# A change to a kernel

A Trainium2 kernel in raw Bass for eight cores. Each change is traced through the code before it is run; then its result is given, and at the end why.

## The inputs

From the reference program:

~~~python
D_MODEL = 1024
BATCH = 32
SEQ = 2048
DEPTH = 1
HEAD_DIM = 64
N_HEADS = D_MODEL // HEAD_DIM
N_HEADS_NA = N_HEADS // 2
N_HEADS_DIL = N_HEADS - N_HEADS_NA
GRID_W = 64
NA_ROWS_MAX = 8
NA_COLS = 16
DIL_PAIRS = ((128, 1), (512, 4), (2048, 16))
ROPE_THETA = 10000.0
N_GROUPS = 4
EXPERTS_PER_GROUP = 8
N_EXPERTS = N_GROUPS * EXPERTS_PER_GROUP
TOP_K_IN_GROUP = 2
D_EXPERT = 512
PLE_DIM = 256
EPS = 1e-6
NEG = -1e30
kernel_name = "hybrid_na_dilated_hiermoe_encoder"
def setup_inputs(seed: int = 0) -> dict:
    key = jax.random.key(seed)
    ks = jax.random.split(key, 23)
    f32 = jnp.float32
    D = D_MODEL
    na_w = N_HEADS_NA * HEAD_DIM
    dil_w = N_HEADS_DIL * HEAD_DIM
    def nrm(k, shape, sc):
        return sc * jax.random.normal(k, shape, f32)
    def gain(k, shape):
        return 1.0 + 0.05 * jax.random.normal(k, shape, f32)
    return {
        "x": nrm(ks[0], (BATCH, SEQ, D), 1.0),
        "p": nrm(ks[1], (DEPTH, BATCH, SEQ, PLE_DIM), 1.0),
        "g_attn": gain(ks[2], (DEPTH, D)),
        "w_qkv": nrm(ks[3], (DEPTH, D, 3 * D), D ** -0.5),
        "q_norm_na": gain(ks[4], (DEPTH, HEAD_DIM)),
        "k_norm_na": gain(ks[5], (DEPTH, HEAD_DIM)),
        "rpb_na": nrm(ks[6], (DEPTH, N_HEADS_NA, 2 * NA_ROWS_MAX - 1, 2 * NA_COLS - 1), 0.5),
        "q_norm_dil": gain(ks[7], (DEPTH, HEAD_DIM)),
        "k_norm_dil": gain(ks[8], (DEPTH, HEAD_DIM)),
        "g_out_na": gain(ks[9], (DEPTH, na_w)),
        "g_out_dil": gain(ks[10], (DEPTH, dil_w)),
        "w_o": nrm(ks[11], (DEPTH, D, D), D ** -0.5),
        "g_ffn": gain(ks[12], (DEPTH, D)),
        "w_router_group": nrm(ks[13], (DEPTH, D, N_GROUPS), D ** -0.5),
        "b_router_group": nrm(ks[14], (DEPTH, N_GROUPS), 0.01),
        "w_router_expert": nrm(ks[15], (DEPTH, N_GROUPS, D, EXPERTS_PER_GROUP), D ** -0.5),
        "b_router_expert": nrm(ks[16], (DEPTH, N_GROUPS, EXPERTS_PER_GROUP), 0.01),
        "w_exp_gate": nrm(ks[17], (DEPTH, N_EXPERTS, D, D_EXPERT), D ** -0.5),
        "w_exp_up": nrm(ks[18], (DEPTH, N_EXPERTS, D, D_EXPERT), D ** -0.5),
        "w_exp_down": nrm(ks[19], (DEPTH, N_EXPERTS, D_EXPERT, D), D_EXPERT ** -0.5),
        "g_ple": gain(ks[20], (DEPTH, D)),
        "w_ple_gate": nrm(ks[21], (DEPTH, D, D), D ** -0.5),
        "w_ple_proj": nrm(ks[22], (DEPTH, PLE_DIM, D), PLE_DIM ** -0.5),
    }
~~~

## The kernel

This version passes the check below. Parts that the changes do not touch are left out, as marked.

~~~python
import contextlib
import heapq
import numpy as np
import concourse.bass as bass
import concourse.mybir as mybir
from concourse.bass_utils import run_bass_kernel_spmd
F32 = mybir.dt.float32
BF16 = mybir.dt.bfloat16
U8 = mybir.dt.uint8
U32 = mybir.dt.uint32
ALU = mybir.AluOpType
AF = mybir.ActivationFunctionType
AX = mybir.AxisListType
S = 2048
D = 1024
NCORES = 8
EPS = 1e-6
NE = 32
# ... lines 19 to 38 left out
        self.alloc = alloc
# ... lines 40 to 58 left out
        self.count = 0
# ... lines 60 to 63 left out
        self.buf = Buf(name, excl=True)
        self.buf.tile = self
# ... lines 66 to 74 left out
        self.psall = psall
# ... lines 76 to 86 left out
class Op:
    __slots__ = ("alts", "deps", "is_dma", "dsem", "nbytes", "prio", "idx", "eng", "fns", "start", "fin", "need_inc",
                 "sem", "val", "succ", "nd", "ts", "te", "first_of", "last_of", "ready", "know", "grp")
# ... lines 90 to 106 left out
class Prog:
    ENGS = ("pe", "act", "dve", "pool", "sp")
    def __init__(self, nc):
        self.nc = nc
        self.E = {"pe": nc.tensor, "act": nc.scalar, "dve": nc.vector, "pool": nc.gpsimd, "sp": nc.sync}
# ... lines 112 to 195 left out
    def schedule(self, rate=285e3, lat=1.9):
# ... lines 197 to 219 left out
        left = len(ops)
# ... lines 221 to 233 left out
        while left:
# ... lines 235 to 274 left out
            for a in o.alts:
                ready[a[0]].remove(o)
                if a[0] == e:
                    al = a
# ... lines 279 to 305 left out
    def emit(self, stack, final):
# ... lines 307 to 329 left out
        for e in self.ENGS:
            for k in range(ep[e] + 1):
                handles[(e, k)] = stack.enter_context(nc.semaphore(f"s_{e}_{k}"))
        for s in self.dsems:
            if s.count:
                s.handle = stack.enter_context(nc.semaphore(f"d_{s.name}"))
# ... lines 336 to 368 left out
        for s in final:
            if s.count:
                self.E["sp"].wait_ge(s.handle, s.count)
        self.nwait = nwait
class Arena:
# ... lines 374 to 376 left out
        self.P = P
        self.top = 0
        self.peak = 0
    def alloc(self, shape, dtype, name="", bufs=1):
        isz = 2 if dtype == BF16 else 4
        n = int(np.prod(shape))
        size = (n * isz + 31) // 32 * 32
        off = self.top
        self.top += size
        self.peak = max(self.peak, self.top)
        assert self.top <= self.n, f"SBUF arena overflow at {name}: {self.top} > {self.n}"
        ap = self.t[:, off:off + n * isz].bitcast(dtype)
        if len(shape) == 2:
            ap = ap.rearrange("p (a b) -> p a b", a=shape[0])
        elif len(shape) == 3:
            ap = ap.rearrange("p (a b c) -> p a b c", a=shape[0], b=shape[1])
        al = self.P.alloc_reg(name, off, off + size)
        if bufs == 1:
            return ap, Buf(name, al)
        return ap, [Buf(f"{name}{i}", al) for i in range(bufs)]
# ... lines 397 to 430 left out
def _na_bias(rpb):
# ... lines 432 to 436 left out
    for R in range(4):
        kind = _na_kind(R)
        for blks, n, ms in _na_groups(R):
            vals = np.empty((8, 128, n), np.float32)
            for (I, J, r0, nr, c0, nc_, off) in blks:
# ... lines 442 to 446 left out
                ci = np.clip(kc - c + 15, 0, 30)
# ... lines 448 to 499 left out
def _rope_tables():
    half = 32
    inv = np.float32(10000.0) ** (-(np.arange(half, dtype=np.float32) / np.float32(half)))
    ang = np.arange(S, dtype=np.float32)[:, None] * inv[None, :].astype(np.float32)
# ... lines 504 to 507 left out
def _ck_layout():
    o = 0
    for n, w in (("ident", 128), ("wr", 288), ("brow", 36), ("gA", 8), ("gO", 8), ("gP", 8), ("gF", 8), ("m01", 1),
                 ("m2", 1), ("mneg", 1), ("pcol", 1), ("mhalf", 1), ("desc4", 4), ("desc32", 32), ("iota", NV), ("iotab", 128)):
# ... lines 512 to 515 left out
_CT = {"G4": (0, 512), "sel": (512, 64), "perm": (576, 128), "tri": (704, 128)}
_CT_N = 832
def _const_tables(inp):
# ... lines 519 to 525 left out
    wcat = np.concatenate([f("w_router_group")[0]] + [f("w_router_expert")[0][g] for g in range(4)], axis=1)
# ... lines 527 to 536 left out
    put("pcol", p[:, None])
    put("mhalf", -0.5)
    put("desc4", 4 - np.arange(4)[None, :])
    put("desc32", 32 - np.arange(32)[None, :])
    put("iota", np.arange(NV)[None, :])
    put("iotab", np.arange(128)[None, :])
    ct = np.zeros((128, _CT_N), np.float32)
    for gi, (qn, kn) in enumerate((("q_norm_na", "k_norm_na"), ("q_norm_dil", "k_norm_dil"))):
        for t, n in enumerate((qn, kn)):
            g = f(n).reshape(64)
            for h in range(2):
                for st in range(3):
                    rows = p[row == 4 * st + 2 * t + h]
                    c0 = (2 * gi + t) * 128 + 64 * h
                    ct[rows[:, None], c0 + np.arange(64)[None, :]] = g[None, :]
    for t in range(2):
        for h in range(2):
            for st in range(3):
                ct[64 * h:64 * h + 64, 512 + 32 * t + 4 * st + 2 * t + h] = 1.0
# ... lines 556 to 562 left out
def build_program(nseq=4, NT=7):
    nc = bass.Bass("TRN2", target_bir_lowering=False)
    def din(name, shape):
        return nc.dram_tensor(name, list(shape), F32, kind="ExternalInput").ap()
    def dscr(name, shape, dt):
        return nc.dram_tensor(name, list(shape), dt).ap()
    NCK = 16 * nseq
    NTOK = S * nseq
    x = din("x", [nseq, S, D])
    pin = din("p", [nseq, S, 256])
    w_qkv = din("w_qkv", [D, 3 * D])
    w_o = din("w_o", [D, D])
    w_eg = din("w_eg", [NE, D, 512])
    w_eu = din("w_eu", [NE, D, 512])
    w_ed = din("w_ed", [NE, 512, D])
    w_pg = din("w_pg", [D, D])
    w_pp = din("w_pp", [256, D])
    g_ffn = din("g_ffn", [1, D])
    c_keep = din("c_keep", [128, _CK_N])
    c_tmp = din("c_tmp", [128, _CT_N])
    c_bias = din("c_bias", [4, 128, _NA_TOT])
    c_mask = din("c_mask", [128, _MK_TOT])
    c_cos = din("c_cos", [128, S])
    c_sin = din("c_sin", [128, S])
    out = nc.dram_tensor("out", [nseq, S, D], F32, kind="ExternalOutput").ap()
    wqk_d = dscr("wqk_d", [8, 128, 2048], BF16)
    wv_d = dscr("wv_d", [128, 8, D], BF16)
    wo_d = dscr("wo_d", [128, 8, D], BF16)
    wpg_d = dscr("wpg_d", [128, 8, D], BF16)
    eb_d = dscr("eb_d", [4, 128, _NA_TOT], BF16)
    vna_d = [dscr(f"vna_d{i}", [S, 768], BF16) for i in range(2)]
    vdl_d = [dscr(f"vdl_d{i}", [4, S, 192], BF16) for i in range(2)]
    x1_d = dscr("x1_d", [NTOK, D], F32)
    h2_d = dscr("h2_d", [NTOK, D], BF16)
    NYR = NE * MR + NT * 128
    tab_d = dscr("tab_d", [128 * NV, 1], U32)
    y_d = dscr("y_d", [NYR, D], F32)
    wx_d = [dscr(f"wx_d{i}", [NE * 128, 4096], BF16) for i in range(3)]
    P = Prog(nc)
    P.tiles = []
    stack = contextlib.ExitStack()
# ... lines 604 to 609 stand in the diff
    def ptile(pool, name=""):
        t = pool.tile(name)
        P.tiles.append(t)
        return t
    DP = "dve"
    FS, FO = 70.0, 0.0
    def d_act(n, small=0.15):
        return small + 0.00084 * n
    def d_dve(n, slow=False):
        return 0.14 + (0.00107 if slow else 0.00055) * n
    def d_pool(n):
        return 0.12 + 0.0021 * n
    def pe(fns, dur, r, w, prio=None):
        return P.op([("pe", dur, fns)], r, w, prio=prio)
    def V(tile, lo=0, hi=None, pat=None, bf=False, rows=None, **kw):
        def f():
            a = tile.ap()
            if bf:
                a = a.bitcast(BF16)
            a = a[:, lo:hi] if rows is None else a[rows, lo:hi]
            return a.rearrange(pat, **kw) if pat else a
        return f
    def trs(t, src, n, idn, bf):
        def one(k):
            o = V(t, k * 128, (k + 1) * 128, bf=bf)
            return lambda e: e.transpose(o(), src(k), idn)
        return [one(k) for k in range(n)]
    def mm(o, l, rh, st, sp):
        return lambda e: e.matmul(o() if callable(o) else o, lhsT=l, rhs=rh, start=st, stop=sp, skip_group_check=True)
    def act(o, i, func, r, w, n, prio=None, **kw):
        return P.op([("act", d_act(n), [lambda e: e.activation(out=R_(o), in_=R_(i), func=func, **kw)])], r, w,
# ... lines 641 to 643 left out
    def tt(o, a, b, opx, r, w, n, slow=True, eng="dve", prio=None):
        f = [lambda e: e.tensor_tensor(out=R_(o), in0=R_(a), in1=R_(b), op=opx)]
        alts = []
        if "dve" in eng:
            alts.append(("dve", d_dve(n, slow), f))
        if "pool" in eng:
            alts.append(("pool", d_pool(n), f))
        return P.op(alts, r, w, prio=prio)
    def square(o, a, r, w, n):
        return P.op([("dve", d_dve(n), [lambda e: e.tensor_tensor(out=o, in0=a, in1=a, op=ALU.mult)]),
                     ("act", d_act(n), [lambda e: e.activation(out=o, in_=a, func=AF.Square)])], r, w)
    def ts(o, a, s1, s2, op0, op1, r, w, n, slow=True, eng="dve", prio=None):
        if s2 is None:
            f = [lambda e: e.tensor_scalar(out=R_(o), in0=R_(a), scalar1=s1, scalar2=None, op0=op0)]
        else:
            f = [lambda e: e.tensor_scalar(out=R_(o), in0=R_(a), scalar1=s1, scalar2=s2, op0=op0, op1=op1)]
        alts = []
        if "dve" in eng:
            alts.append(("dve", d_dve(n, slow), f))
        if "pool" in eng:
            alts.append(("pool", 0.12 + 0.001 * n, f))
        return P.op(alts, r, w, prio=prio)
    def stt(o, a, sc, b, op0, op1, r, w, n, prio=None):
        return P.op([("dve", 0.14 + 0.00118 * n, [lambda e: e.scalar_tensor_tensor(
            out=R_(o), in0=R_(a), scalar=sc, in1=R_(b), op0=op0, op1=op1)])], r, w, prio=prio)
    def cp(o, i, r, w, n, eng="act dve", slow=True, prio=None):
        alts = []
        if "dve" in eng:
            alts.append(("dve", d_dve(n, slow), [lambda e: e.tensor_copy(out=R_(o), in_=R_(i))]))
        if "act" in eng:
            alts.append(("act", d_act(n), [lambda e: e.copy(out=R_(o), in_=R_(i))]))
        if "pool" in eng:
            alts.append(("pool", 0.12 + 0.001 * n, [lambda e: e.tensor_copy(out=R_(o), in_=R_(i))]))
        return P.op(alts, r, w, prio=prio)
    def red(o, i, opx, r, w, n, prio=None):
        return P.op([("dve", d_dve(n, True), [lambda e: e.tensor_reduce(out=R_(o), in_=R_(i), axis=AX.X, op=opx)])],
                    r, w, prio=prio)
    def recip(o, i, r, w, n, prio=None):
        return P.op([("dve", 0.07 + 0.0066 * n, [lambda e: e.reciprocal(out=R_(o), in_=R_(i))])], r, w, prio=prio)
    def gsem(b):
        if b.gsem is None:
            b.gsem = P.sem("g_" + b.name)
        return b.gsem
    def load(o, i, r, w, nbytes, eng="sp", prio=None, after=(), pw=()):
        b = (list(w) + list(pw))[0]
        if eng == "pool":
            lsem = gsem(b)
        else:
            if b.lsem is None:
                b.lsem = P.sem("l_" + b.name)
            lsem = b.lsem
        return P.op([(eng, 0.07 if eng == "sp" else 0.95, [lambda e: e.dma_start(out=o, in_=i)])], r, w, pw,
                    dma=lsem, nbytes=nbytes, prio=prio, after=after)
    def store(o, i, src, pw, nbytes, eng="sp", prio=None):
        if src.ssem is None:
            src.ssem = P.sem("s_" + src.name)
        return P.op([(eng, 0.07, [lambda e: e.dma_start(out=o, in_=i)])], [src], [], pw, dma=src.ssem, nbytes=nbytes,
                    prio=prio)
    def gather(o, src, ix, r, w, nbytes, prio=None):
        return P.op([("pool", 1.25, [lambda e: e.indirect_dma_start(
            out=o, out_offset=None, in_=src, in_offset=bass.IndirectOffsetOnAxis(ap=ix, axis=0))])], r, w,
            dma=gsem(w[0]), nbytes=nbytes, prio=prio)
    ck, bCK = ar.alloc([_CK_N], F32, "ck")
    def C(n):
        o, w = _CK[n]
        return ck[:, o:o + w]
    ident_f = C("ident")
    Wr = C("wr").rearrange("p (k j) -> p k j", j=36)
    ident_b, bIb = ar.alloc([128], BF16, "identb")
    perm_b, bPerm = ar.alloc([128], BF16, "permb")
    tri_b, bTri = ar.alloc([128], BF16, "trib")
    ones_b, bOnes = ar.alloc([128], BF16, "onesb")
    sel_b, bSel = ar.alloc([64], BF16, "selb")
# ... lines 717 to 724 stand in the diff
    Tix, bTix = ar.alloc([NV], U32, "tix")
    Ttl, bTtl = ar.alloc([NT], U32, "ttl")
    Wia, bWia = ar.alloc([NT], U32, "wia")
    six = [ar.alloc([NCK], U32, f"six{k}") for k in range(2)]
    rs_t = [[ar.alloc([16], F32, f"rs{i}_{j}") for j in range(2)] for i in range(2)]
    sm, bSm = ar.alloc([64], F32, "sm", bufs=16)
    persist = ar.top
    dW = {n: Buf(n) for n in [f"wqk{i}" for i in range(8)] + ["wv", "wo", "wpg", "h2d", "yd", "tab"]}
    for i in range(3):
        dW[f"wx{i}"] = Buf(f"wx{i}")
    bEBd = [Buf(f"ebd{i}") for i in range(4)]
    bX1d = [Buf(f"x1d{i}") for i in range(NCK)]
    xT, bXT = ar.alloc([8, S], BF16, "xT", bufs=16)
    oT_lo = ar.top
    oT = ar.t[:, oT_lo:oT_lo + 8 * S * 2].bitcast(BF16).rearrange("p (a b) -> p a b", a=8)
    bOT = []
    for i in range(8):
        bOT += ar.alloc([S], BF16, f"oT{i}", bufs=4)[1]
    csT, bCS = ar.alloc([2, S], BF16, "cs", bufs=2)
    mk, bMk = ar.alloc([_MK_TOT], BF16, "mask")
    wo_lo = ar.top
    EBk = [ar.alloc([2, _NA_LEN[k]], BF16, f"eb{k}") for k in range(3)]
    abr = ar.ring(2, [2, 512], BF16, "ab")
    assert ar.top <= wo_lo + 16384
    ar.top = wo_lo
    Wo = ar.t[:, wo_lo:wo_lo + 16384].bitcast(BF16).rearrange("p (a b) -> p a b", a=8)
    bWo = [ar.alloc([4, D], BF16, f"Wo{i}")[1] for i in range(2)]
    base_T = ar.top
# ... lines 753 to 755 left out
    QK[2] = ar.alloc([2, S], BF16, "QK2", bufs=8)
    lnr = ar.ring(1, [512], F32, "lnr")
    hir = ar.ring(1, [512], BF16, "hi")
    in_hi = ar.top
    QK[0] = ar.alloc([2, S], BF16, "QK0", bufs=8)
    QK[1] = ar.alloc([2, S], BF16, "QK1", bufs=8)
# ... lines 762 to 767 left out
    def vslot(i):
        v_lo = ar.top
# ... lines 770 to 774 left out
        ar.top = v_lo
        v1 = ar.alloc([16, 192], BF16, f"v1_{i}")
        v2 = ar.alloc([16, 192], BF16, f"v2_{i}")
        v3 = ar.alloc([16, 192], BF16, f"v3_{i}")
        Vreg[i] = (vn, vm, v1, v2, v3)
# ... lines 780 to 783 left out
    sqo = [ar.alloc([S], BF16, "sqo", bufs=4)]
    T_hi = ar.top
    ar.top = base_T
    xs = ar.ring(3, [D], F32, "xs")
    xb = ar.ring(2, [D], BF16, "xb")
    Wvn, bWvn = ar.alloc([8, 512], BF16, "wvn")
    vst = ar.ring(2, [4, 192], BF16, "vsn")
    assert ar.top <= in_hi, (ar.top, in_hi)
    ar.top = vlo[1]
    xr = ar.ring(4, [D], F32, "xr")
    x1T = ar.ring(2, [8, 128], F32, "x1T")
    h2 = ar.ring(2, [D], BF16, "h2")
    CUT = 10
    Lg, bL = ar.alloc([16, 36], F32, "Lg", bufs=2)
    assert ar.top <= T_hi, (ar.top, T_hi)
    ar.top = oT_lo + 4 * 4096
    def route_set(n):
        return dict(rsm=ar.alloc([24, n], F32, "rsm", bufs=24), Mb=ar.alloc([32 * n], BF16, "Mb"),
                    rt=ar.ring(5, [n, 32], F32, "rt"), t4=ar.alloc([n, 4], F32, "t4"),
                    tku=ar.alloc([n], U32, "tku"), ixs=[ar.alloc([n], U32, f"ixs{k}_{n}") for k in range(2)])
    RS = [route_set(16)]
    Lr, bLr = ar.alloc([16, 36], F32, "Lr")
    assert ar.top <= oT_lo + 32768
    ar.top = base_T
    RS += [route_set(CUT), route_set(16 - CUT)]
    assert ar.top <= in_hi, (ar.top, in_hi)
    ar.peak = max(ar.peak, T_hi)
    build_program.mem = (persist, base_T, in_hi, T_hi, ar.n)
    assert T_hi <= ar.n, (T_hi, ar.n)
    load(ck, c_keep, [], [bCK], 128 * 4 * _CK_N)
    load(gfb, g_ffn[0:1, :].to_broadcast([128, D]), [], [bGf], 128 * 4096)
    ar.top = oT_lo
    ctmp, bCt = ar.alloc([_CT_N], F32, "ctmp")
    load(ctmp, c_tmp, [], [bCt], 128 * 4 * _CT_N)
    cp(ident_b, ident_f, [bCK], [bIb], 128, "dve")
    cp(perm_b, ctmp[:, 576:704], [bCt], [bPerm], 128, "dve")
    cp(tri_b, ctmp[:, 704:832], [bCt], [bTri], 128, "dve")
    cp(sel_b, ctmp[:, 512:576], [bCt], [bSel], 64, "dve")
    P.op([("pool", 0.2, [lambda e: e.memset(ones_b, 1.0)])], [], [bOnes])
# ... lines 823 to 825 left out
    ts(tokf, C("iota")[:, 0:16], 128.0, C("pcol"), ALU.mult, ALU.add, [bCK], [bTokf], 16)
    G4 = ctmp[:, 0:512].rearrange("p (g f) -> p g f", g=4)
    for g in (0, 2):
        ts(G4[:, g, :], G4[:, g, :], 0.125, None, ALU.mult, None, [bCt], [bCt], 128)
    ghi, bGhi = ar.alloc([4, 128], BF16, "ghi")
    glo, bGlo = ar.alloc([4, 128], F32, "glo")
    cp(ghi, G4, [bCt], [bGhi], 512, "dve")
    tt(glo, G4, ghi, ALU.subtract, [bCt, bGhi], [bGlo], 512)
    ts(glo, glo, C("m2"), None, ALU.mult, None, [bGlo, bCK], [bGlo], 512)
    stt(bcs_b, ghi, C("m01"), glo, ALU.mult, ALU.add, [bGhi, bGlo, bCK], [bBcs], 512)
    tt(Wr, Wr, C("gF").unsqueeze(2).to_broadcast([128, 8, 36]), ALU.mult, [bCK], [bCK], 288)
    assert ar.top <= oT_lo + 2 * 4096
    ar.top = oT_lo + 2 * 4096
# ... lines 839 to 841 left out
    ar.top = oT_lo + 6 * 4096
# ... lines 843 to 845 left out
    assert ar.top <= oT_lo + 32768
    npc = [0]
    def prep_piece(src, col, gain, dst, bd, after=(), only=None, into=None, eng="dve"):
        i = npc[0] % 2 if only is None else only
# ... lines 850 to 852 left out
        load(a, src.rearrange("(k p) n -> p k n", p=128)[:, :, col:col + 128], [], [ba], 1 << 19, after=after)
        tt(b, a, C(gain).unsqueeze(2).to_broadcast([128, 8, 128]), ALU.mult, [ba, bCK], [bb], 1024,
           eng=eng)
        store(dst, b, bb, [bd], 1 << 18)
    def prep_qk(i, **kw):
        return [(lambda t: lambda after=(): prep_piece(
            w_qkv, 1024 * t + 128 * i, "gA", wqk_d[i].rearrange("p (t k c) -> p t k c", t=2, k=8)[:, t],
            dW[f"wqk{i}"], after, **kw))(t) for t in range(2)]
    def prep_sq(src, c0, gain, dst, bd, **kw):
        return [(lambda j: lambda after=(): prep_piece(
            src, c0 + 128 * j, gain, dst[:, :, 128 * j:128 * j + 128], bd, after, **kw))(j) for j in range(8)]
    def prep_eb(pair):
        st = 988
        n = _NA_TOT // st
        def job(q):
            def f(after=()):
                for q_, first in ((q - 1, False), (q, True)):
                    if not 0 <= q_ < n:
                        continue
                    a, b = q_ * st, (q_ + 1) * st
                    f, bf = est_[q_ % 2]
                    g, bg = esb_[q_ % 2]
                    if first:
                        load(f, c_bias[pair][:, a:b], [], [bf], 512 * st, after=after)
                    else:
                        act(g, f, AF.Exp, [bf], [bg], st)
                        store(eb_d[pair][:, a:b], g, bg, [bEBd[pair]], 256 * st)
# ... lines 880 to 890 left out
    def precast(n, after):
        for _ in range(n):
            if not pcq:
                return
            wi, e, src, kk = pcq.pop(0)
# ... lines 896 to 926 left out
        P.prio = 1000 * s
# ... lines 928 to 954 left out
        def f():
            v, bv = vsd[c % 2]
            t = ptile(pM, "v")
            pe([mm(V(t), xT[:, k, c * 128:(c + 1) * 128], Wvd[k // 4][0][:, k % 4, :], k == 0, k == 7)
                for k in range(8)], 1.73, [bXT[c], Wvd[0][1], Wvd[1][1]], [t.buf])
            vw = v.rearrange("p g (t f) -> p g t f", t=3)[:, :, 0::2, :]
            cp(vw, V(t, pat="p (g t f) -> p g t f", g=4, t=2), [t.buf], [bv], 512)
            store(vdl_d[s % 2][:, c * 128:(c + 1) * 128, :].rearrange("g t f -> t g f"), v, bv, [bVD], 265000)
# ... lines 963 to 966 left out
    def proj_steps(s, i):
# ... lines 968 to 976 left out
        def project(t, nb):
            def f():
                pt = ptile(pM, "pj")
                pe([mm(V(pt), w[:, t, k, :], xT[:, k, nb * 512:(nb + 1) * 512], k == 0, k == 7) for k in range(8)],
                   1.73, [bw] + bXT[4 * nb:4 * nb + 4], [pt.buf])
                src = V(pt)
                if na and t == 1:
                    dst, bd = natk(nb), bK[nb]
                    src = V(pt, pat="p (i J j) -> p i J j", i=8, J=4)
                elif na:
                    dst, bd = QT[:, nb * 512:(nb + 1) * 512], bQ[nb]
                elif t == 1:
                    dst, bd = KT[:, nb * 512:(nb + 1) * 512], bK[nb]
                else:
                    dst, bd = rawq[nb]
                raws[(t, nb)] = (dst, bd)
                cp(dst, src, [pt.buf], [bd], 512)
                q, bq = sqr[4 * t + nb]
                if na and t == 1:
                    qv = q.rearrange("p (i J j) -> p i J j", i=8, J=4)
                else:
                    qv = q
                square(qv, dst, [bd], [bq], 512)
# ... lines 1000 to 1014 left out
        def normed(t, nb):
            def f():
                hl, bhl = hlr[i % 2]
                dst, bd = raws[(t, nb)]
                pt = ptile(pM, "bc")
                pe([mm(V(pt), bcs_b[32 * nb:32 * nb + 32, 2 * (0 if na else 1) + t, :], hl[32 * nb:32 * nb + 32, :],
                       True, True)], 0.217, [bhl, bBcs], [pt.buf])
                if na:
                    src = V(pt)
                    if t == 1:
                        src = V(pt, pat="p (i J j) -> p i J j", i=8, J=4)
                    tt(dst, dst, src, ALU.mult, [bd, pt.buf], [bd], 512)
                    return
                m = 4 * t + nb
                ab, bab = abr[m % 2]
                tt(dst, dst, V(pt), ALU.mult, [bd, pt.buf], [bd], 512)
                cs = slice(nb * 512, (nb + 1) * 512)
                tt(ab, dst.unsqueeze(1).to_broadcast([128, 2, 512]), csT[:, :, cs], ALU.mult, [bd] + bCS, [bab], 1024,
                   slow=False, eng=DP)
                rp = ptile(pM, "rp")
                pe([mm(V(rp), ident_b, ab[:, 0, :], True, False), mm(V(rp), perm_b, ab[:, 1, :], False, True)], 0.434,
                   [bab, bIb, bPerm], [rp.buf])
                if t == 1:
                    cp(KT[:, cs], V(rp), [rp.buf], [bK[nb]], 512)
                else:
                    dq = QT.rearrange("p (c r a) -> p c r a", c=4, r=4)[:, :, :, 32 * nb:32 * nb + 32]
                    cp(dq, V(rp, pat="p (a r c) -> p c r a", r=4, c=4), [rp.buf], bQ, 512)
# ... lines 1042 to 1044 left out
    def v_load(s, i, bVN, bVD):
        vn, vm, v1, v2, v3 = Vreg[(i // 2) % 2 if i < 4 else i % 2]
# ... lines 1047 to 1049 left out
        else:
            src = vdl_d[s % 2][i - 4]
# ... lines 1052 to 1056 left out
    def attention(s, i, steps, bVN, bVD, pc):
# ... lines 1058 to 1061 left out
        vn, vm, v1, v2, v3 = Vreg[(i // 2) % 2 if i < 4 else i % 2]
# ... lines 1063 to 1065 left out
        for u in range(4):
# ... lines 1067 to 1123 left out
            for g, (bl, n, mask, bm, bqk_, bvv) in enumerate(groups):
                P.prio = prio + 25.0 * g / ng
                st = ptile(pS, "S")
                fns = []
# ... lines 1128 to 1153 left out
                fns = []
# ... lines 1155 to 1183 left out
        P.prio = 1000 * s + 100 * (i + 1) + 101
        t = ptile(pM, "go")
        fns = []
# ... lines 1187 to 1203 left out
    def out_proj(s, c0, c1):
        (rsa, brsa), (rsb, brsb) = rs_t[s % 2]
        for r in range(c0, c1):
# ... lines 1207 to 1211 left out
            for k0, rs, brs in ((0, rsa, brsa), (4, rsb, brsb)):
                t = ptile(pS, "wo")
                fns = []
# ... lines 1215 to 1245 left out
        P.prio = 1000 * s + 939
        cp(Lr, Lg, bL, [bLr], 576, "dve", slow=False)
    def routing(s, c0, c1, R, Lr, bLr):
# ... lines 1249 to 1254 left out
        def s1(i):
# ... lines 1256 to 1287 left out
        w1, bw1 = RT["w1"]
        w2, bw2 = RT["w2"]
# ... lines 1290 to 1326 left out
    def scatter(r, R, after=()):
        tku, bTku = R["tku"]
        for k in range(2):
            ix, bix = R["ixs"][k]
            P.op([("pool", 1.25, [(lambda ix, r: lambda e: e.indirect_dma_start(
                out=tab_d, out_offset=bass.IndirectOffsetOnAxis(ap=ix[:, r:r + 1], axis=0), in_=tku[:, r:r + 1],
                in_offset=None, bounds_check=bnd, oob_is_err=False))(ix, r)])], [bix, bTku], [],
# ... lines 1334 to 1348 left out
    def eb_load(i):
        for k in range(3):
            e_, be = EBk[k]
            load(e_.rearrange("p h q -> p (h q)"), eb_d[i][:, _NA_OFF[k]:_NA_OFF[k] + 2 * _NA_LEN[k]], [bEBd[i]], [be],
                 512 * _NA_LEN[k])
    for s in range(nseq):
        bVN, bVD = vbufs[s]
        if s == 0:
# ... lines 1357 to 1379 left out
            kw = dict(only=1, eng="pool")
# ... lines 1381 to 1384 left out
        P.prio = 1000 * s + 10
# ... lines 1386 to 1399 left out
        P.prio = 1000 * s + 20
# ... lines 1401 to 1449 left out
    P.prio = 1000 * nseq
    ar.top = persist
# ... lines 1452 to 1468 left out
    ar.peak = max(ar.peak, ar.top)
# ... lines 1470 to 1490 left out
    def expert(W, bW, rows, nt, ntile, orows):
# ... lines 1492 to 1509 left out
        for f in range(4):
            for b in range(nb):
                cs = slice(b * bl, (b + 1) * bl)
                t = ptile(pS, "gu")
                fns = [mm(V(t, 0, bl), wg[:, k, f * 128:(f + 1) * 128], hT[:, k, cs], k == 0, k == 7) for k in range(8)]
                fns += [mm(V(t, 512, 512 + bl), wu[:, k, f * 128:(f + 1) * 128], hT[:, k, cs], k == 0, k == 7)
                        for k in range(8)]
                a0, a1 = b * bl // 128, ((b + 1) * bl + 127) // 128
                pe(fns, 16 * max(0.056, 0.00042 * bl), bhT[a0:a1] + [bW[0], bW[1]], [t.buf])
                sg, bs = sl[nsl[0] % 3]
                nsl[0] += 1
                act(sg[:, 0:bl], V(t, 0, bl), AF.Silu, [t.buf], [bs], bl)
                tt(aT[:, f, cs], V(t, 512, 512 + bl), sg[:, 0:bl], ALU.mult, [t.buf, bs], [baT], bl)
        for a in range(ntile):
# ... lines 1524 to 1526 left out
            if n == 128:
                for hb in range(2):
                    t = ptile(pV, "dn")
                    pe([mm(V(t), aT[:, f, a * 128:(a + 1) * 128], wd[:, f, 512 * hb:512 * hb + 512], f == 0,
                           f == 3) for f in range(4)], 0.87, [baT, bW[2]], [t.buf])
                    cp(y[:, 512 * hb:512 * hb + 512], V(t), [t.buf], [by], 512)
                orows(a, y, by)
            else:
                t = ptile(pV, "dn")
                pe([mm(V(t, rows=slice(64 * hb, 64 * hb + 64)), aT[:, f, a * 128:a * 128 + 64],
                       wd[:, f, 512 * hb:512 * hb + 512], f == 0, f == 3) for f in range(4) for hb in range(2)],
                   0.9, [baT, bW[2]], [t.buf])
                cp(y[:, 0:512], V(t), [t.buf], [by], 512)
                orows(a, y, by)
    def main_rows(e):
        def rows(a, dst, bd):
            n = min(128, MR - 128 * a)
            c = NA_ * e + a
            gather(dst[0:n], h2_d, Tix[0:n, c:c + 1], [bTix, dW["h2d"]], [bd], 2048 * n)
        return rows
    def part_store(o, i, src, nbytes, j):
        key = f"sp{j}"
        if not hasattr(src, key):
            setattr(src, key, P.sem(f"{src.name}_{key}"))
        P.op([("sp", 0.07, [lambda e: e.dma_start(out=o, in_=i)])], [src], [], [dW["yd"]], dma=getattr(src, key),
             nbytes=nbytes)
    def main_out(e):
        def f(a, y, by):
            o = e * MR + 128 * a
            if a < MT - 1:
                store(y_d[o:o + 128, :], y, by, [dW["yd"]], 1 << 19)
            else:
                for hb in range(2):
                    part_store(y_d[o:o + 64, 512 * hb:512 * hb + 512], y[64 * hb:64 * hb + 64, 0:512], by, 1 << 17, hb)
        return f
    def tail_out(g):
        def f(a, y, by):
            o = NE * MR + 128 * g
            part_store(y_d[o:o + 64, :], y[64:128, :], by, 1 << 18, 0)
            part_store(y_d[o + 64:o + 128, :], y[0:64, :], by, 1 << 18, 1)
        return f
    def tail_rows(g):
        def rows(a, dst, bd):
            gather(dst, h2_d, Ttl[:, g:g + 1], [bTtl, dW["h2d"]], [bd], 1 << 18)
        return rows
    for k in range(2):
        P.prio = 1000 * nseq - 1
        wload(k)
    for k, (e, g) in enumerate(order):
        P.prio = 1000 * nseq + 10 * k
# ... lines 1577 to 1580 left out
        if g is None:
# ... lines 1582 to 1584 left out
        if e == 0:
            P.prio = 1000 * nseq + 15
            f5c = lambda i, w=64: f5[:, i, 0:w]
            cnt2 = f5c(0).rearrange("p (e a) -> p e a", a=2)
            for a in range(2):
                ts(cnt2[:, :, a], base_t, MR + 128.0 * a, None, ALU.is_gt, None, [bBase], [bf5[0]], 32)
            src = 0
            sh = 1
            while sh < 64:
                d = 1 + (src == 1)
                cp(f5c(d)[:, 0:sh], f5c(src)[:, 0:sh], [bf5[src]], [bf5[d]], 32, "dve")
                tt(f5c(d)[:, sh:64], f5c(src)[:, sh:64], f5c(src)[:, 0:64 - sh], ALU.add, [bf5[src]], [bf5[d]], 64)
                src = d
                sh *= 2
            pos, bpos = f5c(3), bf5[3]
            tt(pos, f5c(src), f5c(0), ALU.subtract, [bf5[src], bf5[0]], [bpos], 64)
            ts(f5c(4), pos, float(NT), None, ALU.is_lt, None, [bpos], [bf5[4]], 64)
            tt(f5c(4), f5c(4), f5c(0), ALU.mult, [bf5[4], bf5[0]], [bf5[4]], 64)
            ts(f5c(5), f5c(4), -1000.0, 1000.0, ALU.mult, ALU.add, [bf5[4]], [bf5[5]], 64)
            tt(pos, pos, f5c(4), ALU.mult, [bpos, bf5[4]], [bpos], 64)
            tt(pos, pos, f5c(5), ALU.add, [bpos, bf5[5]], [bpos], 64)
            tt(f3, C("iota")[:, 0:NT].unsqueeze(2).to_broadcast([128, NT, 64]),
               pos.unsqueeze(1).to_broadcast([128, NT, 64]), ALU.is_equal, [bCK, bpos], [bf3], 64 * NT)
            ev = f5c(6).rearrange("p (e a) -> p e a", a=2)
            cp(ev, C("iota")[:, 0:32].unsqueeze(2).to_broadcast([128, 32, 2]), [bCK], [bf5[6]], 64, "dve")
            tt(f4, f3, f5c(6).unsqueeze(1).to_broadcast([128, NT, 64]), ALU.mult, [bf3, bf5[6]], [bf4], 64 * NT)
            red(f5c(7, NT), f4, ALU.add, [bf4], [bf5[7]], 64 * NT)
            ts(f5c(20, NT), f5c(7, NT), 128.0, C("pcol"), ALU.mult, ALU.add, [bf5[7], bCK], [bf5[20]], NT)
            cp(Wia, f5c(20, NT), [bf5[20]], [bWia], NT, "dve")
            for hb in range(2):
                h = slice(64 * hb, 64 * hb + 64)
                cp(f5[h, 8, 0:64].rearrange("p (e a) -> p e a", a=2),
                   Tlo[h].rearrange("p (e a) -> p e a", a=NA_)[:, :, MT - hb:MT - hb + 2], [bTlo], [bf5[8]], 64, "dve")
            tt(f4, f3, f5c(8).unsqueeze(1).to_broadcast([128, NT, 64]), ALU.mult, [bf3, bf5[8]], [bf4], 64 * NT)
            red(f5c(9, NT), f4, ALU.add, [bf4], [bf5[9]], 64 * NT)
            cp(Ttl, f5c(9, NT), [bf5[9]], [bTtl], NT, "dve")
            posv = pos.rearrange("p (e a) -> p e a", a=2)
            M0, M1 = float(MR), MR + 128.0
            for k in range(2):
                rk, brk = RT[f"rk{k + 1}"]
                ee, bee = RT[f"e{k + 1}"]
                ww, bww = RT[f"w{k + 1}"]
                c_ = lambda i: f5[:, 10 + i, 0:NCK]
                bc_ = lambda i: bf5[10 + i]
                tt(f1, C("iota")[:, 0:32].unsqueeze(1).to_broadcast([128, NCK, 32]),
                   ee.unsqueeze(2).to_broadcast([128, NCK, 32]), ALU.is_equal, [bCK, bee], [bf1], 32 * NCK)
                for a in range(2):
                    tt(f2, f1, posv[:, :, a].unsqueeze(1).to_broadcast([128, NCK, 32]), ALU.mult, [bf1, bpos], [bf2],
                       32 * NCK)
                    red(c_(a), f2, ALU.add, [bf2], [bc_(a)], 32 * NCK)
                ts(c_(2), rk, M0, None, ALU.is_ge, None, [brk], [bc_(2)], NCK)
                ts(c_(3), rk, M1, None, ALU.is_ge, None, [brk], [bc_(3)], NCK)
                tt(c_(1), c_(1), c_(0), ALU.subtract, [bc_(1), bc_(0)], [bc_(1)], NCK)
                tt(c_(1), c_(1), c_(3), ALU.mult, [bc_(1), bc_(3)], [bc_(1)], NCK)
                tt(c_(0), c_(0), c_(1), ALU.add, [bc_(0), bc_(1)], [bc_(0)], NCK)
                ts(c_(4), c_(0), float(NT), None, ALU.is_lt, None, [bc_(0)], [bc_(4)], NCK)
                ts(c_(5), rk, M1 + 128.0, None, ALU.is_lt, None, [brk], [bc_(5)], NCK)
                tt(c_(4), c_(4), c_(5), ALU.mult, [bc_(4), bc_(5)], [bc_(4)], NCK)
                ts(c_(5), c_(4), -1.0, 1.0, ALU.mult, ALU.add, [bc_(4)], [bc_(5)], NCK)
                tt(c_(5), c_(5), c_(2), ALU.mult, [bc_(5), bc_(2)], [bc_(5)], NCK)
                ts(c_(5), c_(5), -1.0, 1.0, ALU.mult, ALU.add, [bc_(5)], [bc_(5)], NCK)
                stt(c_(6), ee, M0, rk, ALU.mult, ALU.add, [bee, brk], [bc_(6)], NCK)
                stt(c_(7), c_(0), 128.0, rk, ALU.mult, ALU.add, [bc_(0), brk], [bc_(7)], NCK)
                stt(c_(7), c_(3), -128.0, c_(7), ALU.mult, ALU.add, [bc_(3), bc_(7)], [bc_(7)], NCK)
                ts(c_(7), c_(7), NE * M0 - M0, None, ALU.add, None, [bc_(7)], [bc_(7)], NCK)
                tt(c_(7), c_(7), c_(6), ALU.subtract, [bc_(7), bc_(6)], [bc_(7)], NCK)
                tt(c_(7), c_(7), c_(2), ALU.mult, [bc_(7), bc_(2)], [bc_(7)], NCK)
# ... lines 1652 to 1658 stand in the diff
    ar.top = max(ar.top, B_hi)
    Wpg, bWpg = ar.alloc([8, D], BF16, "wpg")
    ar.top = persist
    y1r = ar.ring(4, [D], F32, "y1")
    y2r = ar.ring(4, [D], F32, "y2")
    plr = ar.ring(3, [256], BF16, "pl")
    pTr = ar.ring(3, [2, 128], BF16, "pT")
    xbr = ar.ring(2, [D], BF16, "xb2")
    xTr = ar.ring(2, [8, 128], BF16, "x2T")
    sgr = ar.ring(2, [D], F32, "sg")
    outr = ar.ring(3, [D], F32, "ot")
    assert ar.top <= F_lo
    ar.peak = max(ar.peak, ar.top)
    P.prio = 1000 * nseq + 500
    load(Wpg, wpg_d, [dW["wpg"]], [bWpg], 2 << 20)
    load(Wpp, w_pp.rearrange("(k p) n -> p k n", p=128), [], [bWpp], 1 << 20, eng="pool")
    for m in range(NCK):
        P.prio = 1000 * nseq + 510 + m
        s, r = m // 16, m % 16
        x2, bx2 = x2r[m % 4]
        y1, by1 = y1r[m % 4]
        y2, by2 = y2r[m % 4]
        pl, bpl = plr[m % 3]
# ... lines 1682 to 1686 left out
        load(x2, x1_d[m * 128:(m + 1) * 128, :], [bX1d[m]], [bx2], 1 << 19)
        load(pl, pin[s].rearrange("(a r) j -> r a j", r=16)[r], [], [bpl], 1 << 17, eng="pool")
        gather(y1, y_d, six[0][0][:, m:m + 1], [six[0][1], dW["yd"]], [by1], 1 << 19)
        gather(y2, y_d, six[1][0][:, m:m + 1], [six[1][1], dW["yd"]], [by2], 1 << 19)
        stt(x2, y1, RT["w1"][0][:, m:m + 1], x2, ALU.mult, ALU.add, [by1, bx2, RT["w1"][1]], [bx2], 1024)
        stt(x2, y2, RT["w2"][0][:, m:m + 1], x2, ALU.mult, ALU.add, [by2, bx2, RT["w2"][1]], [bx2], 1024)
        q = 8 + m % 4
        sv = sm[:, 4 * q:4 * q + 1]
        act(sg, x2, AF.Square, [bx2], [bsg, bSm[q]], 1300, accum_out=sv)
        rv = sm[:, 4 * q + 2:4 * q + 3]
        rstd(q)
        cp(xb2, x2, [bx2], [bxb2], 1024, "pool act")
        t = ptile(pM, "ct")
        pe(trs(t, (lambda b_: lambda k: b_[:, k * 128:(k + 1) * 128])(xb2), 8, ident_b, True), 0.45, [bxb2, bIb],
           [t.buf])
        cp(xT2, V(t, pat="p (k q) -> p k q", bf=True, k=8), [t.buf], [bxT2], 1024)
        t = ptile(pM, "cp")
        pe(trs(t, (lambda b_: lambda k: b_[:, k * 128:(k + 1) * 128])(pl), 2, ident_b, True), 0.12, [bpl, bIb],
           [t.buf])
        cp(pT, V(t, 0, 256, "p (k q) -> p k q", bf=True, k=2), [t.buf], [bpT], 256)
        t = ptile(pS, "cg")
        pe([mm(V(t, 512 * hb, 512 * hb + 512), xT2[:, k, :],
               Wpg[:, k, 512 * hb:512 * hb + 512], k == 0, k == 7) for hb in range(2) for k in range(8)], 3.46,
           [bxT2, bWpg], [t.buf])
        act(sg, V(t), AF.Sigmoid, [t.buf, bSm[q]], [bsg], 1100, scale=rv)
        for hb in range(2):
            hs = slice(512 * hb, 512 * hb + 512)
            t = ptile(pV, "cq")
            pe([mm(V(t), pT[:, k, :], Wpp[:, k, hs], k == 0, k == 1) for k in range(2)], 0.44,
               [bpT, bWpp], [t.buf])
            tt(ot[:, hs], V(t), sg[:, hs], ALU.mult, [t.buf, bsg], [bot], 512)
        tt(ot, ot, x2, ALU.add, [bot, bx2], [bot], 1024, eng=DP)
# ... lines 1719 to 1724 stand in the diff
def _host_inputs(inp, nseq, ncores):
    f32 = lambda a: np.ascontiguousarray(np.asarray(a, dtype=np.float32))
    ck, ct = _const_tables(inp)
    cos, sin = _rope_tables()
    shared = {
        "w_qkv": f32(inp["w_qkv"][0]),
        "w_o": f32(inp["w_o"][0]),
        "w_eg": f32(inp["w_exp_gate"][0]),
        "w_eu": f32(inp["w_exp_up"][0]),
        "w_ed": f32(inp["w_exp_down"][0]),
        "w_pg": f32(inp["w_ple_gate"][0]),
        "w_pp": f32(inp["w_ple_proj"][0]),
        "g_ffn": f32(inp["g_ffn"]).reshape(1, D),
        "c_keep": ck,
        "c_tmp": ct,
        "c_bias": _na_bias(f32(inp["rpb_na"])[0]),
        "c_mask": _dil_masks(),
        "c_cos": cos,
        "c_sin": sin,
    }
    xs = f32(inp["x"])
    ps_ = f32(inp["p"][0])
    maps = []
    for i in range(ncores):
        m = dict(shared)
        m["x"] = xs[i * nseq:(i + 1) * nseq]
        m["p"] = ps_[i * nseq:(i + 1) * nseq]
        maps.append(m)
    return maps
def kernel(**inputs):
    B = np.asarray(inputs["x"]).shape[0]
    nseq = B // NCORES
    nc = build_program(nseq=nseq)
    maps = _host_inputs(inputs, nseq, NCORES)
    res = run_bass_kernel_spmd(nc, maps, core_ids=list(range(NCORES)))
    outs = [np.asarray(r["out"], dtype=np.float32) for r in res.results]
    return np.concatenate(outs, axis=0)
~~~

## The check

Each version is built for the chip and then run in the instruction-level simulator with its race detector on. The run must end, and the outputs must be finite and agree with the reference within bounds. A version can fail by a data race, a semaphore race, a deadlock, NaN or inf, wrong values, a read of memory that it has not written, or a refusal by the build. The simulator fills memory that was never written with NaN and refuses most reads of bytes that still belong to an earlier tile.

## Change 1, to the kernel above

~~~diff
--- before.py
+++ after.py
@@ -604,6 +604,7 @@
     ar = Arena(nc, P, stack, 207 * 1024)
     bnd = stack.enter_context(nc.gpsimd.register("bnd"))
     nc.gpsimd.reg_mov(bnd, 128 * NV - 1)
+    left = {e: stack.enter_context(P.E[e].register(f"left_{e}")) for e in P.ENGS}
     psall = stack.enter_context(nc.psum_tensor("psall", [128, 4096], F32))[:, :]
     pS = Pool(psall, [0, 2], 2)
     pM = pV = Pool(psall, [4, 5, 6, 7], 1)
@@ -717,8 +718,10 @@
     bcs_b, bBcs = ar.alloc([4, 128], BF16, "bcsb")
     gfb, bGf = ar.alloc([D], F32, "gfb")
     RT = {}
-    for n in ("rk1", "rk2", "e1", "e2", "w1", "w2"):
+    for n in ("rk1", "rk2", "e1", "e2", "w1", "w2", "v1", "v2"):
         RT[n] = ar.alloc([NCK], F32, n)
+    left_t, bLeft = ar.alloc([4], F32, "left")
+    flag, bFlag = ar.alloc([1], U32, "flag")
     base_t, bBase = ar.alloc([32], F32, "base")
     Tlo, bTlo = ar.alloc([NV], F32, "tlo")
     tokf, bTokf = ar.alloc([16], F32, "tokf")
@@ -1652,7 +1655,19 @@
                 tt(c_(7), c_(7), c_(6), ALU.add, [bc_(7), bc_(6)], [bc_(7)], NCK)
                 tt(c_(7), c_(7), c_(5), ALU.mult, [bc_(7), bc_(5)], [bc_(7)], NCK)
                 cp(six[k][0], c_(7), [bc_(7)], [six[k][1]], NCK, "dve")
+                vv, bvv = RT[f"v{k + 1}"]
+                ts(c_(8), c_(5), -1.0, 1.0, ALU.mult, ALU.add, [bc_(5)], [bc_(8)], NCK)
+                tt(vv, ww, c_(8), ALU.mult, [bww, bc_(8)], [bvv], NCK)
+                red(left_t[:, k:k + 1], c_(8), ALU.add, [bc_(8)], [bLeft], NCK)
                 tt(ww, ww, c_(5), ALU.mult, [bww, bc_(5)], [bww], NCK)
+            tt(left_t[:, 2:3], left_t[:, 0:1], left_t[:, 1:2], ALU.add, [bLeft], [bLeft], 1)
+            left_b, bLb = left_t[:, 3:4].bitcast(BF16)[:, 0:1], bLeft
+            cp(left_b, left_t[:, 2:3], [bLeft], [bLb], 1, "dve")
+            t = ptile(pM, "left")
+            pe([mm(V(t, 0, 1), ones_b, left_b, True, True)], 0.1, [bOnes, bLb], [t.buf])
+            cp(flag, V(t, 0, 1), [t.buf], [bFlag], 1, "dve")
+            for e_ in P.ENGS:
+                P.op([(e_, 0.2, [(lambda r: lambda e: e.reg_load(r, flag[0:1, 0:1]))(left[e_])])], [bFlag], [])
     ar.top = F_lo
     x2r = ar.ring(4, [D], F32, "x2")
     Wpp, bWpp = ar.alloc([2, D], BF16, "wpp")
@@ -1719,6 +1734,128 @@
         store(out[s].rearrange("(a r) d -> r a d", r=16)[r], ot, bot, [], 1 << 19)
     P.schedule()
     P.emit(stack, [outr[i][1].ssem for i in range(3)])
+    ar.top = persist
+    al = lambda shape, dt, n: ar.alloc(shape, dt, n)[0]
+    cf = al([8], F32, "o_cf")
+    ci = al([8], U32, "o_ci")
+    oh = al([NCK], F32, "o_oh")
+    ot_ = al([NCK], F32, "o_ot")
+    s6 = [al([NCK], F32, f"o_s{k}") for k in range(2)]
+    sel = al([8], F32, "o_sel")
+    h2c = al([D], BF16, "o_h2")
+    hTc = al([8, 128], BF16, "o_hT")
+    x2c = al([D], F32, "o_x2")
+    yc = [al([D], F32, f"o_y{k}") for k in range(2)]
+    plf = al([256], F32, "o_plf")
+    plb = al([256], BF16, "o_plb")
+    pTc = al([2, 128], BF16, "o_pT")
+    wc = [al([4096], BF16, f"o_w{k}") for k in range(3)]
+    slc = al([128], BF16, "o_sl")
+    aTc = al([4, 128], BF16, "o_aT")
+    xbc = al([D], BF16, "o_xb")
+    sgc = al([D], F32, "o_sg")
+    Wpg2 = al([8, D], BF16, "o_wpg")
+    Wpp2 = al([2, D], BF16, "o_wpp")
+    osem = nc.alloc_semaphore("osem")
+    V_, G_, A_, T_ = nc.vector, nc.gpsimd, nc.scalar, nc.tensor
+    def step(e, *fns):
+        for i, f in enumerate(fns):
+            if i and e is not T_:
+                e.drain()
+            f()
+        nc.all_engine_barrier()
+    def moves(e, *fns):
+        for f in fns:
+            f().then_inc(osem, 16)
+        e.wait_ge(osem, 16 * len(fns))
+        e.sem_clear(osem)
+        nc.all_engine_barrier()
+    def fetch(o, src, ix):
+        return lambda: G_.indirect_dma_start(out=o, out_offset=None, in_=src,
+                                             in_offset=bass.IndirectOffsetOnAxis(ap=ix, axis=0))
+    def vts(o, i, s1, s2, op0, op1):
+        kw = {} if op1 is None else dict(op1=op1)
+        return lambda: V_.tensor_scalar(out=o, in0=i, scalar1=s1, scalar2=s2, op0=op0, **kw)
+    def vtt(o, a, b, op):
+        return lambda: V_.tensor_tensor(out=o, in0=a, in1=b, op=op)
+    def vcp(o, i):
+        return lambda: V_.tensor_copy(out=o, in_=i)
+    def vstt(o, a, sc, b, op0, op1):
+        return lambda: V_.scalar_tensor_tensor(out=o, in0=a, scalar=sc, in1=b, op0=op0, op1=op1)
+    def tmm(o, l, r, st, sp):
+        return lambda: T_.matmul(o, lhsT=l, rhs=r, start=st, stop=sp, skip_group_check=True)
+    def ttr(o, i):
+        return lambda: T_.transpose(o, i, ident_b)
+    ps = lambda b, n=512: psall[:, 512 * b:512 * b + n]
+    psb = lambda b: psall[:, 512 * b:512 * b + 512].bitcast(BF16)
+    pcol = C("pcol")
+    flat = lambda a: a.rearrange("s t j -> (s t) j")
+    regs = bass.RegisterHandles([left[e] for e in P.ENGS]) if hasattr(bass, "RegisterHandles") else [
+        left[e] for e in P.ENGS]
+    with nc.If(nc.snap(regs, min_val=0, max_val=4 * S * 2) > 0):
+        nc.all_engine_barrier()
+        moves(nc.sync, lambda: nc.sync.dma_start(out=Wpg2, in_=wpg_d))
+        moves(G_, lambda: G_.dma_start(out=Wpp2, in_=w_pp.rearrange("(k p) n -> p k n", p=128)))
+        step(V_, vcp(s6[0], six[0][0]), vcp(s6[1], six[1][0]), lambda: V_.memset(cf[:, 0:1], 0.0))
+        with nc.Fori(0, NCK):
+            nc.all_engine_barrier()
+            fns = [vts(cf[:, 1:2], cf[:, 0:1], 128.0, pcol, ALU.mult, ALU.add),
+                   vcp(ci[:, 0:1], cf[:, 1:2]),
+                   vts(cf[:, 2:3], pcol, 16.0, cf[:, 0:1], ALU.mult, ALU.add)]
+            for j in range(1, nseq):
+                fns += [vts(cf[:, 3:4], cf[:, 0:1], 16.0 * j, 2032.0, ALU.is_ge, ALU.mult),
+                        vtt(cf[:, 2:3], cf[:, 2:3], cf[:, 3:4], ALU.add)]
+            fns += [vcp(ci[:, 1:2], cf[:, 2:3]),
+                    vts(oh, C("iota")[:, 0:NCK], cf[:, 0:1], None, ALU.is_equal, None)]
+            for j, a in enumerate([RT[n][0] for n in ("w1", "w2", "v1", "v2", "e1", "e2")] + s6):
+                fns += [vtt(ot_, oh, a, ALU.mult),
+                        (lambda j: lambda: V_.tensor_reduce(out=sel[:, j:j + 1], in_=ot_, axis=AX.X, op=ALU.add))(j)]
+            fns += [vcp(ci[:, 2:4], sel[:, 6:8]), lambda: V_.memset(cf[:, 4:5], 0.0)]
+            step(V_, *fns)
+            moves(G_, fetch(h2c, h2_d, ci[:, 0:1]), fetch(x2c, x1_d, ci[:, 0:1]), fetch(yc[0], y_d, ci[:, 2:3]),
+                  fetch(yc[1], y_d, ci[:, 3:4]), fetch(plf, flat(pin), ci[:, 1:2]))
+            step(V_, vcp(plb, plf), *[vstt(x2c, yc[k], sel[:, k:k + 1], x2c, ALU.mult, ALU.add) for k in range(2)])
+            step(T_, *[ttr(psb(0)[:, 128 * k:128 * k + 128], h2c[:, 128 * k:128 * k + 128]) for k in range(8)],
+                 *[ttr(psb(1)[:, 128 * k:128 * k + 128], plb[:, 128 * k:128 * k + 128]) for k in range(2)])
+            step(V_, vcp(hTc, psb(0).rearrange("p (k q) -> p k q", k=8)),
+                 vcp(pTc, psb(1)[:, 0:256].rearrange("p (k q) -> p k q", k=2)))
+            with nc.Fori(0, NE):
+                nc.all_engine_barrier()
+                step(V_, vts(cf[:, 5:6], cf[:, 4:5], 128.0, pcol, ALU.mult, ALU.add), vcp(ci[:, 4:5], cf[:, 5:6]),
+                     vts(cf[:, 6:7], sel[:, 4:5], cf[:, 4:5], sel[:, 2:3], ALU.is_equal, ALU.mult),
+                     vts(cf[:, 7:8], sel[:, 5:6], cf[:, 4:5], sel[:, 3:4], ALU.is_equal, ALU.mult),
+                     vtt(cf[:, 6:7], cf[:, 6:7], cf[:, 7:8], ALU.add),
+                     vts(cf[:, 4:5], cf[:, 4:5], 1.0, None, ALU.add, None))
+                moves(G_, *[fetch(wc[k], wx_d[k], ci[:, 4:5]) for k in range(3)])
+                wgc = [wc[k].rearrange("p (k f) -> p k f", k=8) for k in range(2)]
+                wdc = wc[2].rearrange("p (f d) -> p f d", f=4)
+                for f in range(4):
+                    step(T_, *[tmm(ps(2 + m, 128), wgc[m][:, k, 128 * f:128 * f + 128], hTc[:, k, :], k == 0, k == 7)
+                               for m in range(2) for k in range(8)])
+                    step(A_, lambda: A_.activation(out=slc, in_=ps(2, 128), func=AF.Silu))
+                    step(V_, vtt(aTc[:, f, :], ps(3, 128), slc, ALU.mult))
+                step(T_, *[tmm(ps(4 + hb), aTc[:, f, :], wdc[:, f, 512 * hb:512 * hb + 512], f == 0, f == 3)
+                           for hb in range(2) for f in range(4)])
+                step(V_, *[vstt(x2c[:, 512 * hb:512 * hb + 512], ps(4 + hb), cf[:, 6:7],
+                                x2c[:, 512 * hb:512 * hb + 512], ALU.mult, ALU.add) for hb in range(2)])
+            nc.all_engine_barrier()
+            step(A_, lambda: A_.activation(out=sgc, in_=x2c, func=AF.Square, accum_out=sm[:, 0:1]))
+            step(G_, lambda: G_.tensor_scalar(out=sm[:, 2:3], in0=sm[:, 0:1], scalar1=1.0 / D, scalar2=EPS,
+                                              op0=ALU.mult, op1=ALU.add),
+                 lambda: G_.tensor_tensor(out=sm[:, 2:3], in0=sm[:, 2:3], in1=C("mhalf"), op=ALU.pow))
+            step(V_, vcp(xbc, x2c))
+            step(T_, *[ttr(psb(0)[:, 128 * k:128 * k + 128], xbc[:, 128 * k:128 * k + 128]) for k in range(8)])
+            step(V_, vcp(hTc, psb(0).rearrange("p (k q) -> p k q", k=8)))
+            step(T_, *[tmm(ps(2 + hb), hTc[:, k, :], Wpg2[:, k, 512 * hb:512 * hb + 512], k == 0, k == 7)
+                       for hb in range(2) for k in range(8)],
+                 *[tmm(ps(4 + hb), pTc[:, k, :], Wpp2[:, k, 512 * hb:512 * hb + 512], k == 0, k == 1)
+                   for hb in range(2) for k in range(2)])
+            step(A_, lambda: A_.activation(out=sgc, in_=psall[:, 1024:2048], func=AF.Sigmoid, scale=sm[:, 2:3]))
+            step(V_, vtt(sgc, psall[:, 2048:3072], sgc, ALU.mult), vtt(x2c, x2c, sgc, ALU.add),
+                 vts(cf[:, 0:1], cf[:, 0:1], 1.0, None, ALU.add, None))
+            moves(G_, lambda: G_.indirect_dma_start(
+                out=flat(out), out_offset=bass.IndirectOffsetOnAxis(ap=ci[:, 1:2], axis=0), in_=x2c, in_offset=None))
+        nc.all_engine_barrier()
     build_program.info = dict(nops=len(P.ops), nwait=P.nwait, nsem=P.nsem, peak=ar.peak, makespan=P.makespan)
     build_program.prog = P
     return nc
~~~

### Trace

1. The diff, hunk by hunk.
- Hunk 1: five registers `left_pe` to `left_sp`, one per engine, entered on `stack`.
- Hunk 2: persistent SBUF buffers `v1`, `v2` ([64] fp32), `left` ([4] fp32), `flag` ([1] u32).
- Hunk 3: inside `if e == 0`, uses `c_(8)` = `f5[:, 18]`, writes `vv` and `left_t`, one `pM` PSUM tile "left", `flag`, then five `reg_load` ops.
- Hunk 4: after `P.emit`, a hand-synchronised block under `nc.If`, with two nested `Fori`, semaphore `osem`, barriers, PSUM banks 0 to 5 and new buffers placed from `persist`.

2. Space. Hunk 2 adds 256 + 256 + 32 + 32 = 576 bytes below `persist`, against 207 × 1024 = 211968. `T_hi` is formed in left-out lines, so no total can be made. The region asserts such as `ar.top <= wo_lo + 16384` are relative and move together. Hunk 4 asks for about 86 KiB above `persist`, the largest parts being `wc` 24576, `Wpg2` 16384 and four fp32 rows of 4096. That is far below the limit.

3. Who writes `c_(8)`, and does row 18 collide? The old code uses rows 10 to 17 for `c_(0..7)` and row 20 in `f5c(20, NT)`, so row 18 lies inside `f5` and is free. `ts(c_(8), c_(5), -1.0, 1.0, ...)` writes all 64 columns with `[bc_(8)]` declared before both readers. `vv` reads `ww` before `tt(ww, ww, c_(5), ...)` overwrites it; both name `bww`, so the order is declared.

4. `left_t`. k = 0 writes column 0, k = 1 writes column 1, the add writes column 2. `left_t[:, 3:4].bitcast(BF16)[:, 0:1]` is two bytes at byte 12 of a 32-byte-aligned buffer, which is element-aligned. The copy writes exactly those two bytes and the matmul reads exactly those two. The upper half-word stays unwritten and has no reader. All of these ops list `bLeft`.

5. The matmul. `lhsT=ones_b` is [128,128] bf16 and `rhs=left_b` is [128,1] bf16, so the output is [128,1] fp32 in one bank with `start=True`. `cp(flag, V(t, 0, 1), ...)` is a VectorE PSUM read into u32 SBUF of the column just written. Counts per partition are at most 128 and exact in bf16; the sum is at most 16384 = `4 * S * 2`, matching `max_val`.

6. Is the flag zero? `c_(5)` is 0 only for a token with `rk >= MR` that gets no tail tile. From `main_out`, the last main tile has 64 rows, so MR = 128·(MT−1) + 64. Each core routes 8192 × 2 = 16384 assignments over 32 experts, a mean of 512, which suggests MR = 576; the constant itself is left out. A binomial spread is about 22 rows, so 576 is near three spreads above the mean, and NT = 7 tail tiles of 128 rows remain. The printed version zeroes the weight of any dropped token and still agrees with the reference, which fits few or no drops. The likely value of `flag` is 0, and the body of the `If` is then built but not run.

7. The five `reg_load` ops. Each is `P.op([(e_, 0.2, [...])], [bFlag], [])`: a reader of `bFlag` with no write. Each engine must be given a wait for the DVE write of `flag`. The Trainium skill, page "PSUM — Partial Sum Buffer", states that sequencer-only instructions do not wait for earlier engine instructions to complete. So on "dve" itself queue order does not protect the load after `cp(flag, ...)`. The same holds for ordinary same-engine reads such as `tt(c_(1), ...)` after `red(c_(a), ...)`, which depend on the declared `r` list in the same way. The dependency is declared by `[bFlag]`; the lines of `P.op` and `emit` that turn it into a wait are left out. `flag` is never rewritten and lies below `persist`, so no later op needs an increment from a `reg_load`.

8. Does `nc.snap(regs, ...)` see live, loaded registers? The registers are held by `stack`, and no printed line closes it before the `If`. Each load is emitted by `P.emit` on the same engine's stream ahead of the branch. `snap` is the stated way to make a register a value. Whether it takes a five-register group is decided in the library.

9. Legality of the body, which is built even when skipped.
- `vtt(aTc[:, f, :], ps(3, 128), slc, ...)`, `vstt(x2c, ps(4 + hb), ...)` and `vtt(sgc, psall[:, 2048:3072], sgc, ...)` each take one PSUM tensor input.
- GpSimd ops touch only `sm`, `ck` and SBUF tiles.
- The casting load of `Wpp2` is issued from `G_`, as the Trainium skill, page "DMA: Bandwidth & Descriptors", requires for a cast.
- `vts(cf[:, 6:7], sel[:, 4:5], cf[:, 4:5], sel[:, 2:3], ...)` has two pointer scalars, both fp32.
- Matmul outputs are 128 or 512 fp32 columns within one bank. bf16 transposes land on aligned, even runs.
- Gather dtypes match: `h2c`/`h2_d` bf16, `x2c`/`x1_d` fp32, `wc`/`wx_d` bf16 with rows of 4096.
No printed operand breaks a hardware rule.

10. If the body did run: entry. Its buffers overlay `y1r` to `outr`. `emit` ends with SP waiting on the three `outr` store semaphores, and the first line is `nc.all_engine_barrier()`. Every trip m of the final loop feeds its store, so those waits cover the loop's work before any overwrite.

11. If the body did run: `osem`. `moves` issues n DMAs, waits for 16·n (16, 16, then 80, 48, 16 per trip), clears, and meets a barrier. The wait is for the full count of all DMAs in flight, so no partial mix satisfies it. The first increments come from the SP queue and later ones from GpSimd, separated by clear and barrier. The Trainium skill does not say whether one semaphore may serve both queues.

12. If the body did run: indices. Trip m = 0 gives x rows p and out rows 16p. Trip m = 17 gives 16p + 17 + 2032 = 2048 + 16p + 1, matching s = 1, r = 1. Trip m = 63 gives 16p + 63 + 6096 = 6144 + 16p + 15, at most 8191, inside the tensor. Expert rows run 128e + p up to 4095. In `step`, `e.drain()` separates dependent VectorE ops, and a barrier separates engines. `cf[:, 0]`, `cf[:, 4]` and `sel` are written before their first reads. Whether `wx_d` holds all 32 experts depends on `precast`, which is left out.

13. Weighing. No printed line shows a fault on the path that surely runs. The riskiest new access there is `reg_load(r, flag[0:1, 0:1])` after the DVE write, closed by the declared read `[bFlag]`. The long body is probably skipped, and its ordering holds as printed. The remaining risks are a build refusal over the register group, the loops or space, then a race report at the loads or at `osem`. The forecast is a pass, with moderate confidence.

Verdict before the run: it passes the check (chance of passing: 57 in 100).

### Result

The version failed with a semaphore race.

~~~text
SemaphoreRace: Pool (I-35628) drains, which waits for semaphore $239  to reach 16, the software DGE's count for the DMAs it queued on it, but the semaphore is at 0 after being decremented or cleared by Pool (I-35619) without a dma_reset: on hardware Pool is still waiting (dma_reset the semaphore before clearing it).
~~~

## Why change 1 failed

Another version passed the same check. Against the failing version (the hunks that bear on the fault; 3 others are left out):

~~~diff
--- before.py
+++ after.py
@@ -1756,7 +1756,9 @@
     sgc = al([D], F32, "o_sg")
     Wpg2 = al([8, D], BF16, "o_wpg")
     Wpp2 = al([2, D], BF16, "o_wpp")
-    osem = nc.alloc_semaphore("osem")
+    osem = [nc.alloc_semaphore(f"osem{i}") for i in range(6)]
+    o0 = osem[1].num
+    assert [h.num for h in osem[1:]] == list(range(o0, o0 + 5))
     V_, G_, A_, T_ = nc.vector, nc.gpsimd, nc.scalar, nc.tensor
     def step(e, *fns):
         for i, f in enumerate(fns):
@@ -1764,11 +1766,13 @@
                 e.drain()
             f()
         nc.all_engine_barrier()
-    def moves(e, *fns):
-        for f in fns:
-            f().then_inc(osem, 16)
-        e.wait_ge(osem, 16 * len(fns))
-        e.sem_clear(osem)
+    def moves(*fns):
+        for h, f in zip(osem[1:], fns):
+            f().then_inc(h, 16)
+        for h, f in zip(osem[1:], fns):
+            G_.wait_ge(h, 16)
+        G_.dma_reset(range(o0, o0 + 5))
+        G_.sem_clear(range(o0, o0 + 5))
         nc.all_engine_barrier()
     def fetch(o, src, ix):
         return lambda: G_.indirect_dma_start(out=o, out_offset=None, in_=src,
@@ -1790,12 +1794,12 @@
     psb = lambda b: psall[:, 512 * b:512 * b + 512].bitcast(BF16)
     pcol = C("pcol")
     flat = lambda a: a.rearrange("s t j -> (s t) j")
-    regs = bass.RegisterHandles([left[e] for e in P.ENGS]) if hasattr(bass, "RegisterHandles") else [
-        left[e] for e in P.ENGS]
+    regs = bass.RegisterHandles([left[e] for e in P.ENGS])
     with nc.If(nc.snap(regs, min_val=0, max_val=4 * S * 2) > 0):
         nc.all_engine_barrier()
-        moves(nc.sync, lambda: nc.sync.dma_start(out=Wpg2, in_=wpg_d))
-        moves(G_, lambda: G_.dma_start(out=Wpp2, in_=w_pp.rearrange("(k p) n -> p k n", p=128)))
+        nc.sync.dma_start(out=Wpg2, in_=wpg_d).then_inc(osem[0], 16)
+        nc.sync.wait_ge(osem[0], 16)
+        moves(lambda: G_.dma_start(out=Wpp2, in_=w_pp.rearrange("(k p) n -> p k n", p=128)))
         step(V_, vcp(s6[0], six[0][0]), vcp(s6[1], six[1][0]), lambda: V_.memset(cf[:, 0:1], 0.0))
         with nc.Fori(0, NCK):
             nc.all_engine_barrier()
~~~

The fault is `e.sem_clear(osem)` in `moves` when `e` is `G_`. A count of 16 fits a one-DMA call, likely the first on Pool, the load of `Wpp2`. Pool queues the DMA with `.then_inc(osem, 16)`, and the software DGE counts 16 on that semaphore. `e.wait_ge(osem, 16)` passes and the clear (I-35619) sets the value to 0. Pool then drains (I-35628), likely inside the `nc.all_engine_barrier()` that follows; the message does not name the line. The drain waits for 16 and finds 0.

The rule comes from the message: a semaphore counted by GpSimd-queued DMAs needs `dma_reset` before it is cleared. The printed lines of the passing kernel use per-buffer `gsem` semaphores and contain no `sem_clear`, so the case did not arise there.

The repair puts `G_.dma_reset(range(o0, o0 + 5))` before `G_.sem_clear(range(o0, o0 + 5))`. By the message's account this resets the count the drain waits on, a cure rather than a silencing. It also gives each DMA of a `moves` call its own semaphore and moves the SP load to `osem[0]`, never cleared; `dma_reset` alone was not run.

The message states that on hardware Pool would still be waiting, a hang whenever the `If` body executes; no chip run was made.

The trace in hindsight. Step 11 stood on the faulty line and passed it: it "clears, and meets a barrier", and "no partial mix satisfies it". It checked only that `wait_ge` is met by the full count, and assumed that a cleared semaphore leaves no state behind on Pool. The printed code showed the exposure: `e.sem_clear(osem)` is the only printed clear, it acts on a semaphore incremented by `G_` DMAs, and a barrier follows with no `dma_reset`. The question left open there, one semaphore for two queues, is not what the message reports, though the repair separates them too.

Step 6 called the body "built but not run" from a guessed MR = 576, and step 13 discounted it as "probably skipped" and said that "its ordering holds as printed", which the message contradicts. The message names a Pool clear, and the only printed one is in that body, so the check reached it. The counts 16, 16, 80, 48, 16 are right, with the 48 repeating 32 times per outer trip. Step 2's "about 86 KiB" is a miscount: the printed buffers of hunk 4 sum to 72032 bytes, about 70 KiB, which does not bear on the fault.

To carry over. When a change clears and reuses a semaphore that GpSimd-queued DMAs increment, check that a `dma_reset` of it precedes the `sem_clear`, since a later Pool drain waits for the software DGE's count. Trace such code even under an `If` that looks unlikely to be taken.
